# A change to a kernel

A Trainium2 kernel in raw Bass for eight cores. Each change is traced through the code before it is run; then its result is given, and at the end why.

## The inputs

From the reference program:

~~~python
D_MODEL = 2048
BATCH = 1
SEQ = 512
DEPTH = 1
N_MEM = 256
HEAD_DIM = 128
GDN_HEADS = 8
SB_HEADS = 4
MEM_HEADS = 4
GDN_WIDTH = GDN_HEADS * HEAD_DIM
SB_WIDTH = SB_HEADS * HEAD_DIM
MEM_WIDTH = MEM_HEADS * HEAD_DIM
MIX_WIDTH = GDN_WIDTH + SB_WIDTH + MEM_WIDTH
IN_COLS = 4 * GDN_WIDTH + 2 * GDN_HEADS + 3 * SB_WIDTH + MEM_WIDTH
CONV_WIDTH = 4
GDN_CHUNK = 64
SB_BLOCK = 128
PEER_HEADS = 8
PEER_N_KEYS = 128
PEER_N_EXPERTS = PEER_N_KEYS * PEER_N_KEYS
PEER_TOPK = 16
PEER_D_HALF = 128
PEER_D_QUERY = 2 * PEER_D_HALF
PEER_TOKEN_BLOCK = 128
DEEPNORM_ALPHA = (2 * DEPTH) ** 0.25
DEEPNORM_BETA = (8 * DEPTH) ** -0.25
LN_EPS = 1e-5
RMS_EPS = 1e-6
kernel_name = 'hybrid_gdn_stickbreak_mem_peer_deepnorm'
_drawn_inputs = setup_inputs
def setup_inputs(seed: int = 0) -> dict:
    key = jax.random.key(seed)
    ks = jax.random.split(key, 32)
    f32 = jnp.float32
    L = DEPTH
    def nrm(k, shape, scale):
        return jax.random.normal(k, shape, f32) * scale
    def gain(k, shape):
        return 1.0 + 0.02 * jax.random.normal(k, shape, f32)
    def bias(k, shape):
        return 0.02 * jax.random.normal(k, shape, f32)
    dt = jnp.exp(jax.random.uniform(ks[6], (L, GDN_HEADS), f32, math.log(1e-3), math.log(1e-1)))
    return {
        'x': nrm(ks[0], (BATCH, SEQ, D_MODEL), 1.0),
        'mem': nrm(ks[1], (BATCH, N_MEM, D_MODEL), 1.0),
        'ln_emb_w': gain(ks[2], (D_MODEL,)),
        'ln_emb_b': bias(ks[3], (D_MODEL,)),
        'w_in': nrm(ks[4], (L, D_MODEL, IN_COLS), D_MODEL ** -0.5),
        'conv_w': nrm(ks[5], (L, CONV_WIDTH, 3 * GDN_WIDTH), CONV_WIDTH ** -0.5),
        'a_log': jnp.log(jax.random.uniform(ks[7], (L, GDN_HEADS), f32, 1.0, 16.0)),
        'dt_bias': dt + jnp.log(-jnp.expm1(-dt)),
        'gdn_norm_w': gain(ks[8], (L, HEAD_DIM)),
        'sb_norm_w': gain(ks[9], (L, SB_WIDTH)),
        'mem_norm_w': gain(ks[10], (L, MEM_WIDTH)),
        'ln_mem_w': gain(ks[11], (L, D_MODEL)),
        'ln_mem_b': bias(ks[12], (L, D_MODEL)),
        'w_mem_kv': nrm(ks[13], (L, D_MODEL, 2 * MEM_WIDTH), D_MODEL ** -0.5),
        'w_out': nrm(ks[14], (L, MIX_WIDTH, D_MODEL), MIX_WIDTH ** -0.5 * DEEPNORM_BETA),
        'ln1_w': gain(ks[15], (L, D_MODEL)),
        'ln1_b': bias(ks[16], (L, D_MODEL)),
        'peer_wq': nrm(ks[17], (L, D_MODEL, PEER_HEADS * PEER_D_QUERY), D_MODEL ** -0.5),
        'peer_keys1': nrm(ks[18], (L, PEER_N_KEYS, PEER_D_HALF), PEER_D_HALF ** -0.5),
        'peer_keys2': nrm(ks[19], (L, PEER_N_KEYS, PEER_D_HALF), PEER_D_HALF ** -0.5),
        'peer_u': nrm(ks[20], (L, PEER_N_EXPERTS, D_MODEL), D_MODEL ** -0.5),
        'peer_v': nrm(ks[21], (L, PEER_N_EXPERTS, D_MODEL), DEEPNORM_BETA),
        'ln2_w': gain(ks[22], (L, D_MODEL)),
        'ln2_b': bias(ks[23], (L, D_MODEL)),
    }
def setup_inputs(seed=0):
    import zlib
    import numpy as np
    out = dict(_drawn_inputs(seed))
    spreads = {}
    factors = {'gdn_norm_w': 3.017,
     'sb_norm_w': 3.048,
     'mem_norm_w': 2.969,
     'ln2_w': 2.826,
     'ln2_b': 2.879}
    for name, (base, spread) in spreads.items():
        noise = np.random.default_rng([zlib.crc32(name.encode()), seed]).standard_normal(out[name].shape)
        drawn = base * np.exp(spread * noise) if base else spread * noise
        out[name] = __import__('jax').numpy.asarray(drawn.astype(out[name].dtype))
    for name, factor in factors.items():
        out[name] = (out[name] * factor).astype(out[name].dtype)
    return out
~~~

## The kernel

This version passes the check below. Parts that the changes do not touch are left out, as marked.

~~~python
from contextlib import ExitStack, contextmanager
import numpy as np
import concourse.bass as bass
from concourse import mybir
F32 = mybir.dt.float32
F32R = mybir.dt.float32r
U32 = mybir.dt.uint32
ALU = mybir.AluOpType
ACT = mybir.ActivationFunctionType
AX_X = mybir.AxisListType.X
CORES = 8
P = 128
T = 512
OWN = T // CORES
FIRST_OWN = T - OWN
TB = T // P
LAST = TB - 1
D = 2048
KD = D // P
M = 256
MB = M // P
GH, SH, MH = 8, 4, 4
HEADS = GH + SH + MH
TAPS = 4
PAD = TAPS - 1
LEVELS = 7
PH, KEYS, TOPK = 8, 128, 16
# ... lines 28 to 31 left out
UNIT = 2048
COLS = 512
DB = D // COLS
KQ = UNIT // COLS
# ... lines 36 to 46 left out
U_Q, U_K, U_V, U_Z = range(4)
UNITS_MEM, UNITS_ATT, UNITS_GDN, UNITS_OUT, UNITS_Q = 2 * MH, 4 * SH, 4 * GH, DB * HEADS // KQ, 2 * PH
EARLY_HEADS = [*range(GH, HEADS), *range(GH - 1)]
EARLY_BLOCKS = DB * len(EARLY_HEADS)
# ... lines 51 to 53 left out
ATT0 = UNITS_MEM
GDN0 = ATT0 + UNITS_ATT
OUT0 = GDN0 + UNITS_GDN
# ... lines 57 to 63 stand in the diff
SLOT += [RAW + n for n in range(LATE_RAW)]
# ... lines 65 to 75 stand in the diff
def over_columns(col):
# ... lines 77 to 81 left out
class Chain:
    def __init__(self, eng, sem):
        self.eng, self.sem, self.n = eng, sem, 0
# ... lines 85 to 87 left out
    def wait(self):
        self.eng.wait_ge(self.sem, self.n)
# ... lines 90 to 102 left out
class Core:
    def __init__(self, nc, ctx, dram):
# ... lines 105 to 117 left out
        self.raw = sb("w_raw", [P, RAW, UNIT])
        self.bank = ctx.enter_context(nc.psum_tensor("bank", [P, 8, 512], F32))
        self.s_loaded = [sem(f"w_loaded{r}") for r in range(RAW + LATE_RAW)]
        self.s_hi, self.s_lo, self.s_rest = sem("w_hi_done"), sem("w_lo_done"), sem("w_lo_rest_done")
        self.s_split_used, self.s_plain_used = sem("w_split_used"), sem("w_plain_used")
        self.s_ln1, self.s_out = sem("ln1_params_loaded"), sem("out_written")
    def open_activations(self, ctx):
        def sb(name, shape, dt=F32):
            return ctx.enter_context(self.nc.sbuf_tensor(name, shape, dt))
        self.act_hi, self.act_lo = sb("act_hi", [P, KD, T], F32R), sb("act_lo", [P, KD, T], F32R)
        self.act_own = sb("act_own", [P, KD, PAD + OWN])
        self.o_parts = sb("o_parts", [P, HEADS, 2, OWN], F32R)
        self.w_hi, self.w_lo = (sb(n, [P, 2, UNIT], F32R) for n in ("w_hi", "w_lo"))
    def open_memory(self, ctx):
        self.mk, self.mv = (ctx.enter_context(self.nc.sbuf_tensor(n, [P, MH, M], F32)) for n in ("mk", "mv"))
    def open_late_slots(self, ctx):
        self.late_raw = ctx.enter_context(self.nc.sbuf_tensor("late_raw", [P, LATE_RAW, UNIT], F32))
    def slot(self, c):
        n = SLOT[c]
        return self.raw[:, n, :] if n < RAW else self.late_raw[:, n - RAW, :]
    def ln1_params(self):
        return [self.slot(Q0 + 2 + i) for i in range(2)]
    def source(self, c):
# ... lines 141 to 144 left out
        if c < OUT0:
            return self.dram["w_gdn"][c - GDN0]
        if c < Q0:
            return self.dram["w_out"][c - OUT0]
        return self.dram["peer_wq"][c - Q0]
    def wait_slot(self, sp, c):
        before = EARLIER[c][-1:]
        if before and IS_SPLIT[before[0]]:
            self.wait_split(sp, before[0])
        elif before:
            sp.wait_ge(self.s_plain_used, ORDER[before[0]] + 1)
    def load_unit(self, sp, c):
        self.wait_slot(sp, c)
        sp.dma_start(self.slot(c), self.source(c)).then_inc(self.s_loaded[SLOT[c]], 16)
    def wait_loaded(self, eng, c):
# ... lines 160 to 166 stand in the diff
    def split_hi(self, act, c):
        n = ORDER[c]
        self.wait_loaded(act, c)
        if OUT0 < c < Q0:
            act.wait_ge(self.s_split_used, max(ORDER[OUT0], n + 1 - MIX_SLOTS))
        elif n >= 2:
            act.wait_ge(self.s_split_used, n - 1)
        act.activation(self.parts(c)[0], self.slot(c), ACT.Copy).then_inc(self.s_hi, 1)
    def split_lo(self, eng, c):
# ... lines 176 to 188 stand in the diff
        w_hi, w_lo = self.parts(c)
        for m in range(*part):
            k, term = divmod(m, 3)
            if m == 0:
                self.wait_split(pe, c)
            w = (w_lo if term == 2 else w_hi)[:, k * P:(k + 1) * P]
            x = (lo if term == 1 else hi)[:, k, :]
            mm = pe.matmul(out, w, x, start=(m == 0), stop=(m == SPLIT_MM - 1))
            if m == SPLIT_MM - 1:
                mm.then_inc(self.s_split_used, 1)
    def project_plain(self, pe, out, c, x, part=(0, PLAIN_MM)):
        for k in range(*part):
            if k == 0:
                self.wait_loaded(pe, c)
            mm = pe.matmul(out, self.slot(c)[:, k * P:(k + 1) * P], x[:, k, :], start=(k == 0), stop=(k == PLAIN_MM - 1))
            if k == PLAIN_MM - 1:
                mm.then_inc(self.s_plain_used, 1)
def constants(core):
    nc = core.nc
    with phase(nc) as ctx:
# ... lines 209 to 211 left out
        def _(pool):
# ... lines 213 to 218 left out
            pool.affine_select(out=core.ident[:, :], in_=core.ident[:, :], compare_op=ALU.not_equal, fill=1.0,
                               base=0, pattern=[[-1, P]], channel_multiplier=1).then_inc(cut, 1)
            pool.affine_select(out=core.tri_le[:, :], in_=core.tri_le[:, :], compare_op=ALU.is_ge, fill=0.0,
                               base=0, pattern=[[1, P]], channel_multiplier=-1).then_inc(cut, 1)
            pool.affine_select(out=core.tri_ge[:, :], in_=core.tri_ge[:, :], compare_op=ALU.is_ge, fill=0.0,
                               base=0, pattern=[[-1, P]], channel_multiplier=1).then_inc(cut, 1)
            for n, shift in enumerate((-OWN, 0, OWN)):
                if n:
                    pool.wait_ge(cut, 3 + n)
                pool.affine_select(out=core.both[:, :], in_=core.both[:, :], compare_op=ALU.not_equal, fill=1.0,
                                   base=shift, pattern=[[-1, P]], channel_multiplier=1).then_inc(cut, 1)
class LayerNorm:
# ... lines 231 to 233 left out
        self.core, self.slots = core, slots
# ... lines 235 to 240 left out
    def statistics(self, dve, chain, n, x):
        for q in range(DB):
            chain.mark(dve.bn_stats(self.stats[:, n % self.slots, q, :], x[:, q * COLS:(q + 1) * COLS]))
# ... lines 244 to 261 left out
    def center(self, dve, out, x, weight, rows=P):
        dve.scalar_tensor_tensor(out=out, in0=x, scalar=self.mean_var[0:rows, 0, 0:1], in1=weight,
                                 op0=ALU.subtract, op1=ALU.mult).then_inc(self.s_scaled, 1)
# ... lines 265 to 268 left out
    def weigh(self, eng, n, x, weight):
        eng.wait_ge(self.s_scaled, n + 1)
        eng.tensor_tensor(x, x, weight, ALU.mult).then_inc(self.s_weighed, 1)
    def add_bias(self, eng, n, x, bias, signal):
        eng.wait_ge(self.s_weighed, n + 1)
        eng.tensor_tensor(x, x, bias, ALU.add).then_inc(signal, 1)
def embed(core):
# ... lines 276 to 279 left out
    with phase(nc) as ctx:
# ... lines 281 to 284 left out
        mem_hi, mem_lo = sb("mem_hi", [P, KD, M], F32R), sb("mem_lo", [P, KD, M], F32R)
# ... lines 286 to 304 left out
        def _(sp):
# ... lines 306 to 327 left out
            for c in range(len(tiles), UNITS_MEM):
# ... lines 329 to 332 left out
            for c in range(UNITS_MEM, UNITS_MEM + RAW):
# ... lines 334 to 381 left out
        def slots(n, q):
            kind, b = tiles[n]
            hi, lo = (core.act_hi, core.act_lo) if kind == "x" else (mem_hi, mem_lo)
            return [a[:, 4 * q:4 * q + 4, b * P:(b + 1) * P] for a in (hi, lo)]
        @block.scalar
        def _(act):
# ... lines 388 to 397 left out
            def copy(c):
                act.wait_ge(core.s_split_used, ORDER[c] + 1)
# ... lines 400 to 415 left out
        def _(dve):
# ... lines 417 to 423 left out
            def low_parts(n):
                for q in range(4):
                    u = 4 * n + q
                    dve.wait_ge(s_t_hi, u + 1)
                    hi, lo = slots(n, q)
                    dve.tensor_tensor(lo, blocks(turned(n, q)), hi.bitcast(F32), ALU.subtract).then_inc(s_t_lo, 1)
            def center(n):
                dve.wait_ge(s_spread, 1)
                dve.scalar_tensor_tensor(out=row(n), in0=row(n), scalar=ln_mem.mean_var[:, n, 0:1], in1=mem_weight,
                                         op0=ALU.subtract, op1=ALU.mult).then_inc(s_centered, 1)
# ... lines 434 to 467 left out
def attention(core):
    nc, dram = core.nc, core.dram
    bank = core.bank
    with phase(nc) as ctx:
# ... lines 472 to 483 left out
        before, not_before = sb("before", [P, OWN]), sb("not_before", [P, OWN])
# ... lines 485 to 498 left out
        def unit(s, u):
            return ATT0 + 4 * s + u
# ... lines 501 to 607 left out
        def _(act):
            act.preload_act_table_set("natural_log_exp_and_others")
            def copied(c, dst, src, signal, scale=1.0):
                act.wait_ge(core.s_split_used if IS_SPLIT[c] else core.s_plain_used, ORDER[c] + 1)
# ... lines 612 to 621 left out
            for s in range(SH):
                copied(unit(s, U_SQ), sq[:, :], SQ_PS, s_sq, SCALE)
                if s:
                    take_turned(s - 1)
                copied(unit(s, U_MQ), mq[:, :], MQ_PS, s_mq, SCALE)
                copied(unit(s, U_SK), sk[:, :], SK_PS, s_sk)
# ... lines 628 to 637 left out
                core.split_hi(act, unit(s + 1, U_SK) if s + 1 < SH else GDN0 + U_K)
                act.wait_ge(s_arg_masked, s + 1)
                act.activation(z[:, :, :], z[:, :, :], ACT.Exp).then_inc(s_att, 1)
                copied(unit(s, U_SV), sv[:, :], SV_PS, s_sv)
                core.split_hi(act, unit(s + 1, U_SV) if s + 1 < SH else GDN0 + U_V)
            take_turned(SH - 1)
        @block.vector
        def _(dve):
# ... lines 646 to 658 left out
            def weigh(s):
                dve.wait_ge(s_turned, s + 1)
                for kind, head in ((MEM, GH + SH + s), (STICK, GH + s)):
                    hi, lo = core.o_parts[:, head, 0, :], core.o_parts[:, head, 1, :]
                    w = norm_w[:, 2 * s + kind:2 * s + kind + 1]
                    dve.tensor_scalar(hi, OT_PS[:, kind, :], w, None, ALU.mult).then_inc(s_ot, 1)
                    dve.wait_ge(s_ot, 4 * s + 2 * kind + 1)
                    dve.scalar_tensor_tensor(out=lo, in0=OT_PS[:, kind, :], scalar=w, in1=hi.bitcast(F32), op0=ALU.mult,
                                             op1=ALU.subtract).then_inc(s_ot, 1)
            dve.wait_ge(s_g_split, 1)
            dve.tensor_tensor(wg_parts[:, :, 1, :], wg[:, :, :], wg_parts[:, :, 0, :].bitcast(F32), ALU.subtract).then_inc(s_g_split, 1)
            dve.wait_ge(s_params, 16)
            for s in range(SH):
# ... lines 672 to 688 left out
                dve.tensor_tensor(z[:, :, :], z[:, :, :], AFTER_PS, ALU.subtract).then_inc(s_arg, 1)
# ... lines 690 to 692 left out
        def _(pool):
# ... lines 694 to 696 left out
            core.split_lo(pool, unit(0, U_SK))
            pool.tensor_tensor(before[:, :], core.tri_le[:, P - OWN:P], core.ident[:, P - OWN:P], ALU.subtract).then_inc(s_const, 1)
# ... lines 699 to 701 left out
            core.split_lo(pool, unit(0, U_SV))
            for s in range(SH):
# ... lines 704 to 707 left out
                core.split_lo(pool, unit(s + 1, U_SK) if s + 1 < SH else GDN0 + U_K)
                pool.wait_ge(s_arg, s + 1)
                pool.tensor_tensor(z[:, LAST, :], z[:, LAST, :], not_before[:, :], ALU.add).then_inc(s_arg_masked, 1)
                core.split_lo(pool, unit(s + 1, U_SV) if s + 1 < SH else GDN0 + U_V)
            power(SH - 1)
def delta_net(core):
    nc, dram = core.nc, core.dram
    bank = core.bank
    Q, K, V, Z = U_Q, U_K, U_V, U_Z
    with phase(nc) as ctx:
# ... lines 718 to 721 left out
        TOP = LEVELS - 1
        level_mask = sb("level_mask", [P, TOP, P])
# ... lines 724 to 727 left out
        pre_q, pre_z, pre_kv = sb("pre_q", [P, PAD + OWN]), sb("pre_z", [P, OWN]), sb("pre_kv", [P, 2, PAD + T])
        y_q, y_z, y_kv = sb("y_q", [P, OWN]), sb("y_z", [P, OWN]), sb("y_kv", [P, 2, T])
        th, sq_q, sq_k = sb("th", [P, T]), sb("squares_q", [P, OWN]), sb("squares_k", [P, T])
        beta_row = blocks(sq_k[:, :])
        log_run = sb("log_run", [P, T])
        decay, decay_le, exp_run = sb("decay", [P, T]), sb("decay_le", [P, OWN]), sb("exp_run", [P, OWN])
# ... lines 734 to 737 left out
        low_t, qk_t, q_run = sb("low_t", [P, T]), sb("qk_t", [P, OWN]), sb("q_run", [P, OWN])
        inv, inv_t = sb("inv", [P, T]), sb("inv_t", [P, T])
        k_beta, k_end, v_beta = sb("k_beta", [P, T]), sb("k_end", [P, T]), sb("v_beta", [P, T])
        w_t, v_new, state = sb("w_t", [P, T]), sb("v_new", [P, T]), sb("state", [P, P])
# ... lines 742 to 765 left out
        block = ctx.enter_context(nc.Block())
# ... lines 767 to 773 stand in the diff
            return gate_cols[:, :, k, :].rearrange("p h b -> p b h")
# ... lines 775 to 781 left out
        in_own = slice(FIRST_OWN, T)
        PRE = {Q: pre_q[:, :], K: pre_kv[:, 0, :], V: pre_kv[:, 1, :], Z: pre_z[:, :]}
        Y = {Q: y_q[:, :], K: y_k, V: y_v, Z: y_z[:, :]}
        WIDE = {Q: OWN, K: T, V: T, Z: OWN}
        PROJ_PS = {Q: bank[:, 0, 0:PAD + OWN], K: bank[:, 1, :], V: bank[:, 0, :], Z: bank[:, 1, 0:OWN]}
        COPY_TO = {Q: pre_q[:, :], K: pre_kv[:, 0, PAD:PAD + T], V: pre_kv[:, 1, PAD:PAD + T], Z: pre_z[:, :]}
        QK_PS, O_PS, OT_PS = bank[:, 4, 0:OWN], bank[0:OWN, 4, P:2 * P], bank[:, 4, 2 * P:2 * P + OWN]
        def load_runs(eng, h):
            rows = dram["run_rows"].rearrange("(b h) p -> h b p", h=GH)[h]
            eng.dma_start(log_run[:, :].rearrange("p (b n) -> p b n", b=TB), rows.partition_broadcast(P)).then_inc(s_log_run, 16)
        @block.sync
        def _(sp):
# ... lines 794 to 802 left out
            for c in range(GDN0 + RAW, Q0 + 2):
                core.load_unit(sp, c)
            for i, (tile, name) in enumerate(zip(core.ln1_params(), ("ln1_w", "ln1_b"))):
                core.wait_slot(sp, Q0 + 2 + i)
                sp.dma_start(tile, dram[name].partition_broadcast(P)).then_inc(core.s_ln1, 16)
            for c in range(Q0 + 4, Q0 + RAW - 1):
                core.load_unit(sp, c)
        @block.tensor
        def _(pe):
# ... lines 812 to 814 left out
            def turn_keys(h):
                pe.wait_ge(s_y[K], h + 1)
# ... lines 817 to 824 left out
            def project(h, u, part=None):
                if part is None or part[0] == 0:
                    before = {Q: (V, h), K: (Z, h), V: (Q, h + 1), Z: (K, h + 1)}[u]
                    if before[1]:
                        pe.wait_ge(s_copied[before[0]], before[1])
                if u in (K, V):
                    core.project_split(pe, PROJ_PS[u], unit(h, u), core.act_hi, core.act_lo, part or (0, SPLIT_MM))
                else:
                    x = core.act_own[:, :, :] if u == Q else core.act_own[:, :, PAD:PAD + OWN]
                    core.project_plain(pe, PROJ_PS[u], unit(h, u), x, part or (0, PLAIN_MM))
            def interleaved(wide, narrow):
                order = []
                for m in range(SPLIT_MM):
                    order.append((wide, m))
                    n, odd = divmod(m - PLAIN_START, 2)
                    if not odd and 0 <= n < PLAIN_MM:
# ... lines 841 to 850 stand in the diff
                    else:
# ... lines 852 to 864 stand in the diff
                pe.wait_ge(s_partial, d + 1)
                pe.matmul(bank[:, OUT_BANK[d], :], core.both[:, :], core.h1[:, d * COLS:(d + 1) * COLS], start=True, stop=False)
            stream = [(h, u, m) for h in range(1, GH) for u, m in interleaved(K, Q) + interleaved(V, Z)]
            done = [0]
            def fill(n):
                for i in range(done[0], done[0] + n):
                    if i < len(stream):
                        h, u, m = stream[i]
                        project(h, u, (m, m + 1))
                    else:
                        mix(i - len(stream))
                done[0] += n
            def turn_outputs(h):
                pe.wait_ge(s_on, h + 1)
# ... lines 879 to 885 stand in the diff
                    mm = pe.matmul(chunk(bank[:, 5, :], n), chunk(y_k, n), chunk(y_k, n), start=True, stop=True)
# ... lines 887 to 889 left out
                mm.then_inc(s_turned_v, 1)
# ... lines 891 to 901 stand in the diff
                                mm = pe.matmul(chunk(bank[:, 2, :], n), chunk(low_t, n), chunk(inv, n), start=True, stop=True)
# ... lines 903 to 909 stand in the diff
                                mm = pe.matmul(chunk(bank[:, 5, :], n), chunk(prod, n), chunk(inv_t, n), start=True, stop=True)
                            else:
# ... lines 912 to 918 stand in the diff
                                mm = pe.transpose(chunk(bank[:, 3, :], n), chunk(inv_t, n), core.ident[:, :])
                            else:
                                mm = pe.transpose(quarter(bank[:, 3, :], n, 0), quarter(inv_t, n, 0), core.ident[0:P // 2, 0:P // 2])
# ... lines 922 to 928 stand in the diff
                    mm = pe.matmul(chunk(bank[:, 6, :], n), chunk(k_beta, n), chunk(inv_t, n), start=True, stop=True)
                mm.then_inc(s_w_mm, 1)
                for n in range(TB):
# ... lines 932 to 938 left out
                        mm = pe.matmul(chunk(bank[:, 7, :], n), chunk(w_t, n), state[:, :], start=False, stop=True)
# ... lines 940 to 959 stand in the diff
                for part in range(2):
# ... lines 961 to 963 left out
            project(0, K, (SPLIT_MM // 4, SPLIT_MM))
# ... lines 965 to 969 left out
            project(0, V)
# ... lines 971 to 973 left out
            broadcast_betas(0)
# ... lines 975 to 981 stand in the diff
            fold(DB - 1)
        @block.scalar
        def _(act):
            def take(h, u):
                c = unit(h, u)
                act.wait_ge(core.s_split_used if IS_SPLIT[c] else core.s_plain_used, ORDER[c] + 1)
# ... lines 988 to 991 left out
            def tanh_z(h):
                act.wait_ge(s_y[V], h + 1)
# ... lines 994 to 1016 left out
                act.activation(w_t[:, :], bank[:, 6, :], ACT.Copy, scale=-1.0).then_inc(s_w, 1)
# ... lines 1018 to 1024 stand in the diff
                take(h + 1, Q)
                take(h + 1, K)
                core.split_hi(act, later(h, K))
                tanh(h + 1, Q)
                tanh(h + 1, K)
                take(h + 1, Z)
                take(h + 1, V)
                core.split_hi(act, later(h, V))
                exp_of_runs(h + 1)
                take_w(h)
# ... lines 1035 to 1040 stand in the diff
            act.wait_ge(s_g_in, 32)
            act.activation(a_log[:, :], a_log[:, :], ACT.Exp).then_inc(s_g_act, 1)
# ... lines 1043 to 1055 left out
            take(0, K)
            core.split_hi(act, unit(1, K))
            tanh(0, K)
            square(0)
            take(0, V)
            core.split_hi(act, unit(1, V))
            exp_of_runs(0)
            exp_of_decays(0)
            tanh(0, V)
# ... lines 1065 to 1068 left out
        def _(dve):
            chain = Chain(dve, s_chain)
            def conv(h, x, some):
                if some[0] == 0:
                    dve.wait_ge(s_copied[x], h + 1)
                for tap in some:
# ... lines 1075 to 1089 left out
            def decays(h):
                dve.wait_ge(s_log_run, 16 * (h + 1))
                dve.wait_ge(s_exp_run, h + 1)
                chain.link(dve.tensor_tensor(blocks(decay[:, :]), blocks(log_run[:, :]), over_columns(column(G_RUN, h)), ALU.subtract))
# ... lines 1094 to 1120 left out
            def apply_gate(h):
# ... lines 1122 to 1125 left out
                else:
                    hi, lo = core.o_parts[:, h, 0, :], core.o_parts[:, h, 1, :]
                    chain.link(dve.scalar_tensor_tensor(out=y_z[:, :], in0=OT_PS, scalar=norm_w[:, 0:1], in1=y_z[:, :],
# ... lines 1129 to 1138 stand in the diff
                dve.wait_ge(s_beta_b, h + 1)
                dve.tensor_tensor(low_t[:, :], low_t[:, :], bank[:, 3, :], ALU.mult).then_inc(s_low, 1)
                for lv in range(LEVELS):
                    if lv == 0:
# ... lines 1143 to 1151 stand in the diff
                        dve.tensor_tensor(blocks(k_beta[:, :]), blocks(bank[:, 6, :]), over_columns(now[:, C_BETA_EXP, :]), ALU.mult).then_inc(s_taken, 1)
                    else:
                        dve.wait_ge(s_prod_mm, (LEVELS - 1) * h + lv)
                        if lv < TOP:
                            dve.tensor_tensor(blocks(prod[:, :]), blocks(bank[:, 2, :]), over_blocks(level_mask[:, lv, :]), ALU.mult).then_inc(s_prod, 1)
# ... lines 1157 to 1170 stand in the diff
                        dve.wait_ge(s_x_mm, (LEVELS - 1) * h + lv + 1)
                        dve.tensor_copy(quarters(inv, 0), quarters(bank[:, 3, :], 0)).then_inc(s_x, 1)
                    elif lv + 1 < TOP:
                        dve.wait_ge(s_x_mm, (LEVELS - 1) * h + lv + 1)
# ... lines 1175 to 1182 stand in the diff
                        dve.tensor_tensor(blocks(v_beta[:, :]), blocks(bank[:, 7, :]), over_columns(column(G_BETA_HALF, h)), ALU.mult).then_inc(s_taken, 1)
# ... lines 1184 to 1186 left out
                    if lv == 2:
# ... lines 1188 to 1190 left out
                        if more:
                            dve.wait_ge(s_q_run, h + 1)
                            conv(h + 1, Q, range(TAPS))
                    if more and lv == 3:
                        silu(h + 1, Q)
                    if more and lv == 4:
                        conv(h + 1, K, (0, 1))
                    if more and lv == 5:
# ... lines 1199 to 1204 stand in the diff
                    if n < LAST:
# ... lines 1206 to 1212 left out
                    if more and n == 0:
                        conv(h + 1, V, (0, 1))
                    if more and n == 1:
                        conv(h + 1, V, (2, 3))
                        norms(h + 1)
                    if more and n == 2:
                        decays(h + 1)
                    if not more and n == 0:
                        add_partial(2)
                if more:
                    columns(h + 1)
                    silu(h + 1, V)
# ... lines 1225 to 1233 stand in the diff
                if d < DB - 1:
                    dve.wait_ge(s_mixed, d + 1)
                else:
                    dve.wait_ge(core.s_split_used, ORDER[OUT0 + EARLY_BLOCKS // KQ - 1] + 1)
                x = core.h1[:, d * COLS:(d + 1) * COLS]
                dve.scalar_tensor_tensor(out=x, in0=x, scalar=ALPHA, in1=bank[:, d % 2, :], op0=ALU.mult, op1=ALU.add).then_inc(s_partial, 1)
# ... lines 1240 to 1268 left out
            link(dve.tensor_tensor(gabs[:, :, :], gtotal[:, :, :], gx[:, :, :], ALU.subtract))
# ... lines 1270 to 1276 left out
            dve.wait_ge(s_cut, 2 * TOP - 1)
            chain.link(dve.tensor_scalar(norm_w[:, :], norm_w[:, :], 0.5, None, ALU.mult))
# ... lines 1279 to 1285 stand in the diff
            columns(0)
            silu(0, V)
# ... lines 1288 to 1292 left out
        def _(pool):
# ... lines 1294 to 1302 left out
            def turn(h):
# ... lines 1304 to 1307 left out
                if h:
# ... lines 1309 to 1324 stand in the diff
            pool.affine_select(out=odd, in_=odd, compare_op=ALU.not_equal, fill=1.0, base=0,
                               pattern=[[-2, P // 2], [0, 1]], channel_multiplier=1).then_inc(s_cut, 1)
            for lv in range(1, TOP):
                s = 1 << lv
                n = P // (2 * s)
                low = level_mask[:, lv, :].rearrange("p (n s) -> p n s", s=2 * s)[:, :, 0:s]
                pool.memset(low, 1.0).then_inc(s_fill, 1)
                pool.wait_ge(s_fill, lv + 1)
                pool.affine_select(out=low, in_=low, compare_op=ALU.is_ge, fill=0.0, base=-s,
                                   pattern=[[-2 * s, n], [0, s]], channel_multiplier=1).then_inc(s_cut, 1)
# ... lines 1335 to 1343 stand in the diff
            power(GH - 1)
def project_queries(core, pe, h1_t, h, some):
    for k in some:
        i, j = divmod(k, KD // 2)
        c = Q0 + 2 * h + i
        if j == 0:
            core.wait_loaded(pe, c)
        mm = pe.matmul(core.bank[:, QUERY_BANK, 0:2 * P], h1_t[:, k, :], core.slot(c)[:, j * 2 * P:(j + 1) * 2 * P],
                       start=(k == 0), stop=(k == KD - 1))
        if j == KD // 2 - 1:
            mm.then_inc(core.s_plain_used, 1)
def mix_out(core, h1_t, keys, s_keys):
    nc, dram, h1 = core.nc, core.dram, core.h1
    bank = core.bank
    with phase(nc) as ctx:
# ... lines 1359 to 1367 left out
        QUARTER_KD = KD // DB
        last_unit = Q0 - 1
        def cols(tile, d):
            return tile[:, d * COLS:(d + 1) * COLS]
        @block.sync
        def _(sp):
            sp.dma_start(keys[:, :, :], dram["peer_keys"].rearrange("p (s k) -> p s k", s=2)).then_inc(s_keys, 16)
            for c in range(Q0 + RAW, Q0 + RAW + LATE_RAW):
                core.load_unit(sp, c)
            core.load_unit(sp, Q0 + RAW - 1)
            sp.wait_ge(s_normed, DB)
            for c in range(Q0 + 2, Q0 + 4):
                core.load_unit(sp, c)
        @block.tensor
        def _(pe):
            core.wait_loaded(pe, last_unit)
            for d in range(DB):
                mm = pe.matmul(bank[:, OUT_BANK[d], :], core.o_last[:, :, :].rearrange("p a n -> p (a n)"),
                               cols(core.slot(last_unit), d), start=False, stop=True)
                mm.then_inc(s_mixed if d < DB - 1 else core.s_plain_used, 1)
# ... lines 1388 to 1397 left out
            project_queries(core, pe, h1_t, 0, range(KD - QUARTER_KD, KD))
# ... lines 1399 to 1405 left out
        def _(dve):
            chain = Chain(dve, s_chain)
            for d in range(DB):
                if d < DB - 1:
                    dve.wait_ge(s_mixed, d + 1)
                else:
                    dve.wait_ge(core.s_plain_used, ORDER[last_unit] + 1)
# ... lines 1413 to 1416 left out
            for some in (range(DB // 2), range(DB // 2, DB)):
                for d in some:
                    ln.center(dve, cols(h1, d), bank[:, OUT_BANK[d], :], cols(ln_w, d))
                dve.wait_ge(ln.s_rstd, 1)
                for d in some:
                    ln.finish(dve, d, cols(h1, d), cols(ln_b, d), s_normed)
# ... lines 1423 to 1425 left out
def experts(core, h1_t, keys, s_keys):
    nc, dram, h1 = core.nc, core.dram, core.h1
    bank = core.bank
    U_SLOTS, V_SLOTS, V_LATE, LAG, GROUP = 5, 5, 4, 5, 4
    C = TOPK * TOPK
    with phase(nc) as ctx:
# ... lines 1432 to 1439 left out
        top, pos = sb("top", [P, 1, TOPK]), sb("pos", [P, 1, TOPK], U32)
# ... lines 1441 to 1456 left out
        def cols(tile, d):
            return tile[:, d * COLS:(d + 1) * COLS]
        out_rows = v_rows[0:OWN, 0, :]
        @block.sync
        def _(sp):
            for c in range(Q0 + RAW + LATE_RAW, UNITS):
                core.load_unit(sp, c)
            sp.wait_ge(core.s_plain_used, ORDER[UNITS - 1] + 1)
            for tile, name in ((ln_w, "ln2_w"), (ln_b, "ln2_b")):
                sp.dma_start(tile, dram[name].partition_broadcast(OWN)).then_inc(s_params, 16)
            for d in range(DB):
                sp.wait_ge(s_normed, d + 1)
                sp.dma_start(dram["out"][:, d * COLS:(d + 1) * COLS], cols(out_rows, d)).then_inc(core.s_out, 16)
            sp.wait_ge(core.s_out, 16 * DB)
        @block.tensor
        def _(pe):
            for h in range(PH):
                if h:
                    pe.wait_ge(s_q, h)
                    project_queries(core, pe, h1_t, h, range(KD))
# ... lines 1477 to 1488 left out
            for d in range(DB):
                pe.wait_ge(s_acc, STEPS + 1 + d)
                pe.matmul(bank[0:OWN, 4 + d, :], core.both[:, 0:OWN], cols(acc, d), start=True, stop=True).then_inc(s_folded, 1)
        @block.scalar
        def _(act):
            def queries(h):
                act.wait_ge(core.s_plain_used, ORDER[Q0 + 2 * h + 1] + 1)
# ... lines 1496 to 1526 left out
        def _(dve):
# ... lines 1528 to 1544 left out
            def route(h):
# ... lines 1546 to 1554 left out
                dve.tensor_tensor(gate[:, :], top[:, 0, :], top[:, 0, 0:1].to_broadcast([P, TOPK]), ALU.subtract).then_inc(s_shifted, 1)
# ... lines 1556 to 1641 left out
        core = Core(nc, ctx, dram)
# ... lines 1643 to 1694 left out
    for core in range(CORES):
# ... lines 1696 to 1709 left out
~~~

## The check

Each version is built for the chip and then run in the instruction-level simulator with its race detector on. The run must end, and the outputs must be finite and agree with the reference within bounds. A version can fail by a data race, a semaphore race, a deadlock, NaN or inf, wrong values, a read of memory that it has not written, or a refusal by the build. The simulator fills memory that was never written with NaN and refuses most reads of bytes that still belong to an earlier tile.

## Change 1, to the kernel above

~~~diff
--- before.py
+++ after.py
@@ -57,7 +57,8 @@
 Q0 = OUT0 + UNITS_OUT
 IS_SPLIT = [True] * UNITS_MEM + [u in (U_SK, U_SV) for _ in range(SH) for u in range(4)]
 IS_SPLIT += [u in (U_K, U_V) for _ in range(GH) for u in range(4)]
-IS_SPLIT += [True] * (UNITS_OUT - 1) + [False] * (1 + UNITS_Q)
+PLAIN_MIX = (1, 2)
+IS_SPLIT += [i not in PLAIN_MIX for i in range(UNITS_OUT - 1)] + [False] * (1 + UNITS_Q)
 UNITS = len(IS_SPLIT)
 ORDER = [sum(x == IS_SPLIT[c] for x in IS_SPLIT[:c]) for c in range(UNITS)]
 SLOT = [c % (EARLY if c < UNITS_MEM else RAW) for c in range(Q0 + RAW)]
@@ -65,11 +66,14 @@
 SLOT += [SLOT[c - RAW - LATE_RAW] for c in range(len(SLOT), UNITS)]
 EARLIER = [[b for b in range(c) if SLOT[b] == SLOT[c]] for c in range(UNITS)]
 SPLIT_MM, PLAIN_MM = 3 * KD, KD
-MIX_MM, MIX_SLOTS = 2 * EARLY_BLOCKS, KD * T // UNIT
+MIX_SLOTS = KD * T // UNIT
+MIX = [(b, term) for b in range(EARLY_BLOCKS) for term in (range(2) if IS_SPLIT[OUT0 + b // KQ] else (None,))]
+PIECES = 4
+PIECE = UNIT // PIECES
 AHEAD = 31
-FILLS = [(6, 5, 5, 4, 3, 4, 2)] * (GH - 2) + [(5, 5, 5, 3, 1, 0, 1), (6, 5, 4, 3, 2, 2, 2)]
-SHARED_MEM, SHARED_OUT, SHARE = range(2, UNITS_MEM), range(OUT0 + 2, Q0 - 1), 1408
-SHARED = [*SHARED_MEM, *SHARED_OUT]
+FILLS = [[6] + [5] * 16 + [5] * 2 + [4] + [3, 4, 3, 4, 3, 4, 3] + [2, 2]] * (GH - 2)
+FILLS += [[6] + [5] * 16 + [3] * 2 + [1] + [2, 1, 2, 1, 2, 1, 2] + [1, 1], [3] + [2] * 2 + [4, 5] * 7 + [4] * 2 + [4] + [3] * 7 + [0]]
+SHARED, SHARE = range(2, UNITS_MEM), 1408
 PLAIN_START = 6
 def over_blocks(tile):
     return tile.unsqueeze(1).to_broadcast([P, TB, tile.shape[-1]])
@@ -160,7 +164,7 @@
         eng.wait_ge(self.s_loaded[SLOT[c]], 16 * (len(EARLIER[c]) + 1))
     def parts(self, c):
         if OUT0 < c < Q0:
-            j = (c - OUT0 - 1) % MIX_SLOTS
+            j = (ORDER[c] - ORDER[OUT0] - 1) % MIX_SLOTS
             flat = (a[:, :, :].rearrange("p k t -> p (k t)") for a in (self.act_hi, self.act_lo))
             return [a[:, j * UNIT:(j + 1) * UNIT] for a in flat]
         return self.w_hi[:, ORDER[c] % 2, :], self.w_lo[:, ORDER[c] % 2, :]
@@ -176,13 +180,19 @@
         hi, lo = self.parts(c)
         eng.wait_ge(self.s_hi, ORDER[c] + 1)
         cols = slice(0, SHARE if c in SHARED else UNIT)
+        eng.tensor_tensor(lo[:, cols], self.slot(c)[:, cols], hi[:, cols].bitcast(F32), ALU.subtract).then_inc(self.s_lo, PIECES)
+    def split_piece(self, eng, c, i):
+        hi, lo = self.parts(c)
+        cols = slice(i * PIECE, (i + 1) * PIECE)
+        if i == 0:
+            eng.wait_ge(self.s_hi, ORDER[c] + 1)
         eng.tensor_tensor(lo[:, cols], self.slot(c)[:, cols], hi[:, cols].bitcast(F32), ALU.subtract).then_inc(self.s_lo, 1)
     def split_rest(self, eng, c):
         hi, lo = self.parts(c)
         eng.wait_ge(self.s_hi, ORDER[c] + 1)
         eng.tensor_tensor(lo[:, SHARE:], self.slot(c)[:, SHARE:], hi[:, SHARE:].bitcast(F32), ALU.subtract).then_inc(self.s_rest, 1)
     def wait_split(self, eng, c):
-        eng.wait_ge(self.s_lo, ORDER[c] + 1)
+        eng.wait_ge(self.s_lo, PIECES * (ORDER[c] + 1))
         if c in SHARED:
             eng.wait_ge(self.s_rest, SHARED.index(c) + 1)
     def project_split(self, pe, out, c, hi, lo, part=(0, SPLIT_MM)):
@@ -767,7 +777,9 @@
         def unit(h, u):
             return GDN0 + 4 * h + u
         def later(h, u):
-            return unit(h + 2, u) if h + 2 < GH else OUT0 + (K, V).index(u)
+            return unit(h + 2, u) if h + 2 < GH else MIX_SPLIT[(K, V).index(u)]
+        MIX_SPLIT = [c for c in range(OUT0, Q0 - 1) if IS_SPLIT[c]]
+        EARLY_HI = 4
         def chunk(tile, n):
             return tile[:, n * P:(n + 1) * P]
         def kind(k):
@@ -841,10 +853,10 @@
                         order.append((narrow, n))
                 return order
             def mix(n):
-                b, term = divmod(n, 2)
+                b, term = MIX[n]
                 d, i = divmod(b, len(EARLY_HEADS))
                 c, place = OUT0 + b // KQ, b % KQ
-                first, last = i == 0 and term == 0, i == len(EARLY_HEADS) - 1 and term == 1
+                first, last = i == 0 and not term, i == len(EARLY_HEADS) - 1 and term != 0
                 if first:
                     if d < 2:
                         pe.wait_ge(s_copied[(V, Z)[d]], GH)
@@ -852,13 +864,15 @@
                         pe.wait_ge(s_partial, d - 1)
                 if place == 0 and term == 0:
                     core.wait_split(pe, c)
-                if EARLY_HEADS[i] == GH - 2 and n < 2 * len(EARLY_HEADS):
+                elif place == 0 and term is None:
+                    core.wait_loaded(pe, c)
+                if EARLY_HEADS[i] == GH - 2 and d == 0:
                     pe.wait_ge(s_ot, GH - 1)
-                w = core.parts(c)[term][:, place * COLS:(place + 1) * COLS]
-                mm = pe.matmul(bank[:, d % 2, :], core.o_parts[:, EARLY_HEADS[i], :, :].rearrange("p a n -> p (a n)"), w,
-                               start=first, stop=last)
-                if place == KQ - 1 and term == 1:
-                    mm.then_inc(core.s_split_used, 1)
+                o = core.o_parts[:, EARLY_HEADS[i], :, :].rearrange("p a n -> p (a n)")
+                w = (core.slot(c) if term is None else core.parts(c)[term])[:, place * COLS:(place + 1) * COLS]
+                mm = pe.matmul(bank[:, d % 2, :], o.bitcast(F32) if term is None else o, w, start=first, stop=last)
+                if place == KQ - 1 and term != 0:
+                    mm.then_inc(core.s_plain_used if term is None else core.s_split_used, 1)
                 elif last:
                     mm.then_inc(s_mixed, 1)
             def fold(d):
@@ -879,7 +893,7 @@
                 pe.transpose(OT_PS, o[:, :], core.ident[0:OWN, 0:OWN]).then_inc(s_o_turned, 1)
             def turn(h):
                 more = h + 1 < GH
-                first, level, top, inverse, values, states, end = FILLS[h]
+                places = iter(FILLS[h])
                 for x in (Q, K, V):
                     pe.wait_ge(s_y[x], h + 1)
                 for n in range(TB):
@@ -891,11 +905,10 @@
                 if h:
                     pe.wait_ge(s_o, h)
                 pe.matmul(QK_PS, chunk(y_k, LAST), y_q[:, :], start=True, stop=True).then_inc(s_qk, 1)
-                fill(first)
+                fill(next(places))
                 for lv in range(LEVELS):
-                    some = level if lv < TOP else top
                     if lv:
-                        fill(some)
+                        fill(next(places))
                         pe.wait_ge(s_x, (LEVELS - 1) * h + lv)
                         for n in range(TB):
                             if lv < TOP:
@@ -903,7 +916,7 @@
                             else:
                                 mm = pe.matmul(quarter(bank[:, 2, :], n, 0), quarter(low_t, n, 1), quarter(inv, n, 0), start=True, stop=True)
                         mm.then_inc(s_prod_mm, 1)
-                        fill(some)
+                        fill(next(places))
                         pe.wait_ge(s_prod, (LEVELS - 1) * h + lv)
                         for n in range(TB):
                             if lv < TOP:
@@ -912,7 +925,7 @@
                                 mm = pe.matmul(quarter(bank[:, 5, :], n, 1), quarter(prod, n, 0), quarter(inv, n, 1), start=True, stop=True)
                         mm.then_inc(s_xt_mm, 1)
                     if lv < TOP:
-                        fill(level)
+                        fill(next(places))
                         pe.wait_ge(s_xt, LEVELS * h + lv + 1)
                         for n in range(TB):
                             if lv + 1 < TOP:
@@ -922,7 +935,7 @@
                         mm.then_inc(s_x_mm, 1)
                     if lv == 0 and h:
                         turn_outputs(h - 1)
-                fill(inverse)
+                fill(next(places))
                 pe.wait_ge(s_xt, LEVELS * (h + 1))
                 pe.wait_ge(s_taken, 4 * (h + 1))
                 for n in range(TB):
@@ -940,20 +953,21 @@
                     mm.then_inc(s_v_mm, 1)
                     if n == LAST:
                         pe.matmul(O_PS, q_run[:, :], state[:, :], start=True, stop=False)
-                    fill(values)
+                    fill(next(places))
                     pe.wait_ge(s_v, TB * h + n + 1)
                     if n < LAST:
                         pe.matmul(bank[:, 5, 0:P], chunk(k_end, n), chunk(v_new, n), start=True, stop=True).then_inc(s_s_mm, 1)
-                        fill(states)
+                        fill(next(places))
                     else:
                         pe.matmul(O_PS, qk_t[:, :], chunk(v_new, n), start=False, stop=True).then_inc(s_o_mm, 1)
                     if n == 1 and more:
                         turn_keys(h + 1)
                         square_sums(h + 1)
-                fill(end)
+                fill(next(places))
                 if more:
                     broadcast_betas(h + 1)
-                    fill(end)
+                    fill(next(places))
+                assert not [*places], h
             project(0, K, (0, SPLIT_MM // 4))
             pe.wait_ge(s_g_copied, 1)
             for b in range(TB):
@@ -975,7 +989,7 @@
             fill(AHEAD)
             for h in range(GH):
                 turn(h)
-            assert done[0] == len(stream) + MIX_MM, done
+            assert done[0] == len(stream) + len(MIX), done
             for d in range(DB - 1):
                 fold(d)
             turn_outputs(GH - 1)
@@ -1018,7 +1032,7 @@
             def turn(h):
                 tanh_z(h)
                 if h + 1 == GH:
-                    for c in range(OUT0 + 2, Q0 - 1):
+                    for c in MIX_SPLIT[EARLY_HI:]:
                         core.split_hi(act, c)
                     take_w(h)
                     return
@@ -1035,6 +1049,9 @@
                 square(h + 1)
                 exp_of_decays(h + 1)
                 tanh(h + 1, V)
+                if h + 2 == GH:
+                    for c in MIX_SPLIT[2:EARLY_HI]:
+                        core.split_hi(act, c)
             act.activation(ab_t, bank[0:4 * GH, GATES_BANK, :], ACT.Copy).then_inc(s_g_copied, 1)
             act.preload_act_table_set("natural_log_exp_and_others")
             take(0, Q)
@@ -1129,10 +1146,17 @@
                                                         op0=ALU.mult, op1=ALU.mult))
                     chain.link(dve.tensor_copy(hi, y_z[:, :]))
                     dve.tensor_tensor(lo, y_z[:, :], hi.bitcast(F32), ALU.subtract).then_inc(s_ot, 1)
+            lowered = [0]
+            split_units = [unit(h, u) for h in range(1, GH) for u in (K, V)] + MIX_SPLIT
+            def lower(n):
+                for i in range(lowered[0], lowered[0] + n):
+                    core.split_piece(dve, split_units[i // PIECES], i % PIECES)
+                lowered[0] += n
             def turn(h):
                 more = h + 1 < GH
                 chain.mark(dve.tensor_copy(now[:, :, :], col[:, :, :]))
                 chain.mark(dve.tensor_copy(q_scale_now[:, :], q_scale[:, :]))
+                lower(2 if more else 3)
                 dve.wait_ge(s_kk, h + 1)
                 dve.wait_ge(s_decay, h + 1)
                 chain.link(dve.tensor_tensor(low_t[:, :], bank[:, 5, :], decay[:, :], ALU.mult))
@@ -1143,9 +1167,7 @@
                         dve.wait_ge(s_low, h + 1)
                         chain.link(dve.tensor_tensor(blocks(inv_t[:, :]), blocks(low_t[:, :]), over_blocks(level_mask[:, 0, :]), ALU.mult))
                         dve.tensor_tensor(blocks(inv_t[:, :]), blocks(inv_t[:, :]), over_blocks(core.ident[:, :]), ALU.add).then_inc(s_xt, 1)
-                        if not more:
-                            split_rest(0)
-                            split_rest(1)
+                        lower(1 if more else 3)
                         if h:
                             norm(h - 1)
                         dve.wait_ge(s_turned_k, h + 1)
@@ -1157,14 +1179,18 @@
                         else:
                             dve.tensor_copy(quarters(prod, 0), quarters(bank[:, 2, :], 0)).then_inc(s_prod, 1)
                         if not more:
-                            split_rest(2 * lv + 1)
+                            lower(2 if lv < TOP else 3)
+                        elif lv in (1, 3, 4, 5):
+                            lower(1)
                         dve.wait_ge(s_xt_mm, (LEVELS - 1) * h + lv)
                         if lv < TOP:
                             dve.tensor_tensor(inv_t[:, :], inv_t[:, :], bank[:, 5, :], ALU.add).then_inc(s_xt, 1)
                         else:
                             dve.tensor_copy(quarters(inv_t, 1), quarters(bank[:, 5, :], 1)).then_inc(s_xt, 1)
                     if not more:
-                        split_rest(2 * lv + 2)
+                        lower(2 if 0 < lv < TOP else 3)
+                    elif lv == 3:
+                        lower(1)
                     if lv + 1 == TOP:
                         dve.wait_ge(s_xt, LEVELS * h + lv + 1)
                         dve.tensor_copy(quarters(inv, 1), inv_t[P // 2:P, :].rearrange("p (b a n) -> p b a n", b=TB, a=2)[:, :, 1, :])
@@ -1175,8 +1201,10 @@
                         dve.tensor_copy(inv[:, :], bank[:, 3, :]).then_inc(s_x, 1)
                     if lv == 0 and h:
                         apply_gate(h - 1)
-                    if not more and lv in (2, 4):
-                        add_partial(lv // 2 - 1)
+                    if not more and 0 < lv < TOP:
+                        lower(2)
+                    if not more and lv in (1, 4):
+                        add_partial(lv // 4)
                     if lv == 1:
                         dve.tensor_tensor(blocks(k_end[:, :]), blocks(bank[:, 6, :]), over_columns(now[:, C_TO_END, :]), ALU.mult).then_inc(s_taken, 1)
                         dve.wait_ge(s_turned_v, h + 1)
@@ -1199,6 +1227,8 @@
                         conv(h + 1, K, (2, 3))
                 if more:
                     silu(h + 1, K)
+                else:
+                    lower(PIECES * len(split_units) - lowered[0])
                 for n in range(TB):
                     dve.wait_ge(s_v_mm, TB * h + n + 1)
                     dve.tensor_copy(chunk(v_new, n), chunk(bank[:, 7, :], n)).then_inc(s_v, 1)
@@ -1225,9 +1255,6 @@
                 measure(h)
                 if not more:
                     add_partial(DB - 1)
-            def split_rest(i):
-                if i < len(SHARED_OUT):
-                    core.split_rest(dve, SHARED_OUT[i])
             def add_partial(d):
                 if d == 0:
                     dve.wait_ge(s_rows, 16)
@@ -1279,7 +1306,9 @@
             conv(0, Q, range(TAPS))
             silu(0, Q)
             conv(0, K, range(TAPS))
+            lower(2)
             silu(0, K)
+            lower(2)
             decays(0)
             norms(0)
             conv(0, V, range(TAPS))
@@ -1309,16 +1338,8 @@
                     pool.wait_ge(s_o_mm, h)
                 pool.tensor_tensor(q_run[:, :], y_q[:, :], exp_run[:, :], ALU.mult).then_inc(s_q_run, 1)
                 if h + 1 < GH:
-                    core.split_lo(pool, later(h, K))
-                    if h + 2 == GH:
-                        core.split_lo(pool, later(h, V))
                     inv_norms(h + 1)
-                    if h + 2 < GH:
-                        core.split_lo(pool, later(h, V))
                     masked_decay(h + 1)
-                else:
-                    for c in range(OUT0 + 2, Q0 - 1):
-                        core.split_lo(pool, c)
             pool.memset(level_mask[:, :, :], 0.0).then_inc(s_fill, 1)
             pool.wait_ge(s_fill, 1)
             odd = level_mask[:, 0, :].rearrange("p (n s) -> p n s", s=2)[:, :, 1:2]
@@ -1335,9 +1356,7 @@
                 pool.wait_ge(s_cut, 2 * lv)
                 pool.affine_select(out=low, in_=low, compare_op=ALU.is_ge, fill=0.0, base=2 * s - 1,
                                    pattern=[[2 * s, n], [0, s]], channel_multiplier=-1).then_inc(s_cut, 1)
-            core.split_lo(pool, unit(1, K))
             inv_norms(0)
-            core.split_lo(pool, unit(1, V))
             masked_decay(0)
             for h in range(GH):
                 turn(h)
~~~

### Trace

1. The diff, in order.
 - `PLAIN_MIX`, `IS_SPLIT`: units OUT0+1 and OUT0+2 become plain, which shifts `ORDER`.
 - `MIX`, `PIECES`, `PIECE`, `FILLS`, `SHARED`: list of mix items, four 512-column pieces, new fill table, shared range cut to memory units.
 - `parts`: ring index j taken from `ORDER`.
 - `split_lo`, `split_piece`, `wait_split`: `s_lo` counts four per unit.
 - `later`, `MIX_SPLIT`, `EARLY_HI`: which units ScalarE splits.
 - `mix`: plain term, fp32 matmul on `core.slot(c)`, `s_plain_used`.
 - TensorE `turn`: `next(places)` in place of seven named sizes.
 - ScalarE `turn`: two splits moved to the end of turn 6.
 - VectorE: `lower(...)` calls; `split_rest` for mix units removed.
 - GpSimd: `split_lo` calls removed from this phase.

2. Mix counts. UNITS_OUT = 4·16/4 = 16, so 15 early units, 13 split and 2 plain. `MIX` has 13·4·2 + 2·4 = 112 items. Each `interleaved` list is 48 + 16 = 64 items (narrow ones inserted after m = 6, 8, ..., 36) and ends with (wide, 47). The stream is 7·128 = 896 items; with the mix, 1008. Fills: 31 + 6·128 + 106 + 103 = 1008, so the assertion holds. Places per turn: 1 + 1 + 15 + 2 + 1 + 7 + 2 = 29 for h < 7 and 28 for h = 7; the lists have 29, 29 and 28 entries, so `next` never runs dry.

3. Does the `s_lo` count stay consistent? Attention's GpSimd adds 4 per unit; here VectorE alone adds 1 per piece. `split_units` has 14 + 13 = 27 units, 108 pieces, starting with unit(1,K), in `ORDER` order. The prelude lowers 4 pieces and turns 0 to 6 lower 2 + 1 + 4 + 1 = 8 each. At most about 45·4 = 180 is reached. The increment by 4 on an elementwise instruction departs from the Trainium skill overview's remark that compute semaphores go by 1; whether the build objects is not shown, so nothing is concluded from it.

4. Are the pieces written after the older reader of `w_lo`? Piece 0 waits `s_hi`, and `split_hi` has waited `s_split_used >= n - 1`, so the unit two earlier is consumed. For the mix units after OUT0 it waits `max(ORDER[OUT0], n + 1 - 4)`. With j counted from `ORDER`, OUT0+3 gets slot 0 and the fifth ring unit returns to slot 0 only after the first is used. This closes.

5. Plain mix units. Place 0 waits `wait_loaded`; place 3 increments `s_plain_used` in `ORDER` order, after all Q and Z units and before `last_unit`. The operands are an SBUF fp32 view of hi|lo and a 512-column fp32 slot, one bank of output. b = 14 lies in split unit OUT0+3, so `s_mixed` still fires there. Heads 0 to 5 are read from n = 12 in turn 7, after the `s_y` waits; head 6 waits `s_ot`. This closes.

6. Can `lower` stall VectorE against TensorE in an ordinary turn, say h = 0? TensorE starts at 31 done. V1 (index 64) is first needed in the second fill of level 2 (62 to 67). Its pieces 4 to 7 come at turn start, level 0 and level 1. K2's pieces wait for ScalarE's `split_hi` after `take(1, K)`; K1 ends at index 63, in that same level 2 fill, and VectorE first asks at level 3. K2 is needed in the inverse fill (127 to 131), after level 5's last piece. No cycle.

7. ScalarE's order within a turn: `take(h + 1, Z)`, `take(h + 1, V)`, `core.split_hi(act, later(h, V))`, `exp_of_runs(h + 1)`, `take_w(h)`. So w_t of head h is written only after `take(h + 1, V)`, which waits `s_split_used >= ORDER[c] + 1`. That increment sits on m = SPLIT_MM - 1 of V(h+1), the last item of the head's 128.
 Does TensorE issue that item before it needs w_t? For h = 0 to 5 the item is the 97th of the turn (128(h+1) - 31 - 128h = 97). First 6, levels 80, top 10 make 96; the inverse fill makes 100. It is issued before `s_w_mm`. This closes for those turns.

8. The same count for h = 6, which uses `[6] + [5] * 16 + [3] * 2 + [1] + [2, 1, 2, 1, 2, 1, 2] + [1, 1]`. The turn starts with 31 + 768 = 799 done. After first, levels and top: 799 + 6 + 80 + 6 = 891. After the inverse fill of 1: 892. After n = 0's fills of 2 and 1: 895. Items 0 to 894 are issued; V7's m = 47 is item 895, not yet issued. The old tuple (5, 5, 5, 3, ...) gave 799 + 5 + 80 + 10 + 3 = 897 after its inverse fill, so it had passed that point.

9. What does TensorE execute next, at n = 1? `mm = pe.matmul(chunk(bank[:, 7, :], n), chunk(w_t, n), state[:, :], start=False, stop=True)` comes before `mm.then_inc(s_v_mm, 1)` and before that n's `fill(next(places))`. Its indentation puts it under a condition inside the loop, which fits skipping n = 0, where no state exists. At n = 1 the state of chunk 0 is needed, so w_t is read there. The wait on `s_w` is among the left-out lines 932 to 938, but w_t comes only from `take_w(6)`, whose activation increments `s_w`; a correct read must be held on it.

10. The cycle: TensorE at n = 1 of turn 6 holds for `take_w(6)`. ScalarE is in program order at `take(7, V)`, holding for V7's last matmul. That matmul is item 895, in the fill behind TensorE's hold. The Trainium skill's PSUM page states that ScalarE's queue is strict FIFO, and the TensorE page that matmuls stay in program order, so neither can step past. VectorE supplies neither signal.

11. Weighing: legality of the increment by 4 is a small open point at build. The cycle in step 10 is independent of timing, missed by exactly one item. Were the left-out wait absent, w_t would be read unordered instead, but a wait is what a passing base must hold. Forecast: the run stops in turn 6 of the delta phase with TensorE and ScalarE waiting on each other.

Verdict before the run: it deadlocks (chance of passing: 6 in 100).

### Result

The version deadlocked.

~~~text
DeadlockException: Deadlock detected!
simulate(): machine quiescent with 11 timeline(s) still parked — deadlock:
  Core 0: ACT waits for PE, PE waits for ACT.
  Core 0: ACT is stuck at I-4911 (Activation, kernel.py:1002): w_split_used (Sem114) is 31 and must be >= 32. PE I-4311 (Matmult, kernel.py:206) would add 1, but comes 3 instructions after I-4308, where PE is stuck; 13 more instructions would add to it.
  Core 0: PE is stuck at I-4308 (EventSemaphore, just before kernel.py:950): delta_w_ready (Sem174) is 6 and must be >= 7. ACT I-4919 (Activation, kernel.py:1031) would add 1, but comes 5 instructions after I-4911, where ACT is stuck; 1 more instruction would add to it.
  Core 0: PL is stuck at I-6394 (TensorTensor, kernel.py:1325): delta_sums_plus_eps (Sem148) is 14 and must be >= 16. DVE I-6097 (TensorScalarPtr, kernel.py:1115) would add 1, but comes 9 instructions after I-6083, where DVE is stuck; 1 more instruction would add to it.
  Core 0: DVE is stuck at I-6083 (TensorScalarPtr, kernel.
~~~

## Trying a fix

Steps 7 to 10 found this fault. ACT's w_split_used 31 against 32 is take(7, V), with ORDER 31; PE's delta_w_ready 6 against 7 is the wait for take_w(6). The Matmult of line 206 behind PE is item 895 of step 8.

~~~diff
--- before.py
+++ after.py
@@ -73,5 +73,5 @@
 AHEAD = 31
 FILLS = [[6] + [5] * 16 + [5] * 2 + [4] + [3, 4, 3, 4, 3, 4, 3] + [2, 2]] * (GH - 2)
-FILLS += [[6] + [5] * 16 + [3] * 2 + [1] + [2, 1, 2, 1, 2, 1, 2] + [1, 1], [3] + [2] * 2 + [4, 5] * 7 + [4] * 2 + [4] + [3] * 7 + [0]]
+FILLS += [[6] + [5] * 16 + [3] * 2 + [5] + [1] * 7 + [1, 1], [3] + [2] * 2 + [4, 5] * 7 + [4] * 2 + [4] + [3] * 7 + [0]]
 SHARED, SHARE = range(2, UNITS_MEM), 1408
 PLAIN_START = 6
~~~

The inverse fill now ends at 799 + 6 + 80 + 6 + 5 = 896, so V7 is whole before w_t is awaited. The list keeps 29 places and sum 106, leaving turn 7's start at 905. Its splits need 976 items before take_w(7) and get 987. Mix item 0 moves to n = 0, where take(7, V) can complete. Left-out waits, and races that the deadlock hid, remain the risk. Chance of passing: 85 in 100.

The patched version passed the check.

The run confirms that turn 6 no longer stalls and that the turn 7 row, left as it was, builds and completes. A chip was not tried. The patch cures the fault: the program now issues item 895 in the inverse fill. It gives up four items of filler among the seven fills between the chunks, and leaves the split and the plain units as the change set them.

## Why change 1 failed

The deciding rule is in-order issue on both sides: the Trainium skill's PSUM page gives ScalarE a strict FIFO, and its TensorE page keeps matmuls in program order. Work that another engine must see finished before it produces a value must therefore be issued ahead of the wait on that value.

Before the change only `AHEAD` and the sizes of the fills issued ahead of the wait on w_t protected these lines; no semaphore or assertion that is shown did. A chip would hang too (not run).

The trace in hindsight. Steps 7 to 10 decided it, and the message matches them. Step 6's "(62 to 67)" and "(127 to 131)" hold as the counts issued before and after those fills. Counted from 0, the fills issue items 62 to 66 and 127 to 130; items 64 and 128 lie inside, so its conclusion stands. Step 9 inferred the wait and the skipped chunk 0 from left-out lines. The message confirms the wait; that it stands in chunk 1 is likely, since item 895 follows three instructions later. Step 3's doubt about increments of 4 at build is settled for this check, because the failing version built and ran and the patched version passed with them; the chip is not settled by that.

To carry over. When fill sizes between in-order engines are retuned, recount for every turn that the last matmul another engine must see finished is issued before the wait on what that engine produces afterwards; a matching total does not show it.
